# A change to a kernel

A Trainium2 kernel in Tile. Each change is traced through the code before it is run; then its result is given, and at the end why.

## The inputs

From the reference program:

~~~python
D_MODEL = 1024
BATCH = 1
SEQ = 1024
DEPTH = 1
DEC_BATCH = 1
DEC_SEQ = 1024
PAST_LEN = 128
D_MIX = D_MODEL
MLA_HEADS = 4
NOPE_DIM = 128
ROPE_DIM = 64
V_DIM = 128
QK_DIM = NOPE_DIM + ROPE_DIM
Q_LORA = 256
KV_LORA = 128
ROPE_THETA = 10000.0
Q_BLOCK = 128
MLA_WIDTH = MLA_HEADS * V_DIM
FOURIER_WIDTH = D_MIX - MLA_WIDTH
F_GROUPS = 8
F_GROUP_DIM = FOURIER_WIDTH // F_GROUPS
D_IN = Q_LORA + KV_LORA + ROPE_DIM + FOURIER_WIDTH
D_FF = int(math.ceil(8 * D_MODEL / 3 / 256) * 256)
N_MOD = 6
EPS = 1e-6
kernel_name = "hybrid_mla_fnet_adaln_encoder"
_drawn_inputs = setup_inputs
def setup_inputs(seed: int = 0) -> dict:
    key = jax.random.key(seed)
    ks = jax.random.split(key, 24)
    f32 = jnp.float32
    def nrm(k, shape, fan_in, mult=1.0):
        return jax.random.normal(k, shape, f32) * (mult * fan_in ** -0.5)
    def gain(k, shape):
        return 1.0 + 0.05 * jax.random.normal(k, shape, f32)
    return {
        "x_prompt": jax.random.normal(ks[0], (BATCH, SEQ, D_MODEL), f32),
        "x_sample": jax.random.normal(ks[1], (DEC_BATCH, DEC_SEQ, D_MODEL), f32),
        "c_prompt": jax.random.normal(ks[2], (BATCH, D_MODEL), f32),
        "c_sample": jax.random.normal(ks[3], (DEC_BATCH, D_MODEL), f32),
        "w_ada": nrm(ks[4], (DEPTH, D_MODEL, N_MOD * D_MODEL), D_MODEL, 0.5),
        "b_ada": 0.02 * jax.random.normal(ks[5], (DEPTH, N_MOD * D_MODEL), f32),
        "g_mix": gain(ks[6], (DEPTH, D_MODEL)),
        "w_in": nrm(ks[7], (DEPTH, D_MODEL, D_IN), D_MODEL),
        "g_q_lat": gain(ks[8], (DEPTH, Q_LORA)),
        "w_uq": nrm(ks[9], (DEPTH, Q_LORA, MLA_HEADS * QK_DIM), Q_LORA),
        "g_kv_lat": gain(ks[10], (DEPTH, KV_LORA)),
        "w_ukv": nrm(ks[11], (DEPTH, KV_LORA, MLA_HEADS * (NOPE_DIM + V_DIM)), KV_LORA),
        "w_four": nrm(ks[12], (DEPTH, F_GROUPS, F_GROUP_DIM, F_GROUP_DIM), F_GROUP_DIM),
        "w_out": nrm(ks[13], (DEPTH, D_MIX, D_MODEL), D_MIX),
        "g_ffn": gain(ks[14], (DEPTH, D_MODEL)),
        "w_gate": nrm(ks[15], (DEPTH, D_MODEL, D_FF), D_MODEL),
        "w_up": nrm(ks[16], (DEPTH, D_MODEL, D_FF), D_MODEL),
        "w_down": nrm(ks[17], (DEPTH, D_FF, D_MODEL), D_FF),
        "g_final": gain(ks[18], (D_MODEL,)),
    }
def setup_inputs(seed=0):
    import zlib
    import numpy as np
    out = dict(_drawn_inputs(seed))
    spreads = {}
    factors = {'b_ada': 2.799,
     'g_mix': 6.41,
     'g_q_lat': 8.0,
     'w_uq': 3.144,
     'g_kv_lat': 8.0,
     'g_ffn': 3.898}
    for name, (base, spread) in spreads.items():
        noise = np.random.default_rng([zlib.crc32(name.encode()), seed]).standard_normal(out[name].shape)
        drawn = base * np.exp(spread * noise) if base else spread * noise
        out[name] = __import__('jax').numpy.asarray(drawn.astype(out[name].dtype))
    for name, factor in factors.items():
        out[name] = (out[name] * factor).astype(out[name].dtype)
    return out
~~~

## The kernel

This version passes the check below. Parts that the changes do not touch are left out, as marked.

~~~python
import functools
import math
from contextlib import ExitStack
import numpy as np
import concourse.bass as bass
import concourse.tile as tile
from concourse import mybir
from concourse.masks import make_identity
from concourse._compat import with_exitstack
F32 = mybir.dt.float32
F32R = mybir.dt.float32r
BF16 = mybir.dt.bfloat16
# ... lines 13 to 17 left out
P = 128
D = 1024
N = 1024
NC = D // P
HEADS = 4
# ... lines 23 to 33 left out
NF = FF // P
# ... lines 35 to 47 left out
def hybrid_encoder_kernel(ctx: ExitStack, tc: tile.TileContext, a: dict):
    nc = tc.nc
    here = {}
    def rd(t):
        return t.bitcast(F32)
    def split(hi, lo, src, eng=None):
        here["a"] = nc.scalar.copy(hi, src).ins
        here["v"] = (eng or nc.vector).tensor_tensor(out=lo, in0=src, in1=rd(hi), op=ALU.subtract).ins
    def first(early, late):
        tc.add_manual_dep(late, early.name, mybir.DependencyInfo(mybir.DependencyClass.NoSync, mybir.DependencyReason.DATA),
                          reason="order")
    def behind():
        st = ExitStack()
        st.enter_context(tc.issue_after(here["a"]))
        st.enter_context(tc.issue_after(here["v"]))
        return st
    def mm3(out, lh, ll, rh, rl, first, last, cont=False):
        nc.tensor.matmul(out, lh, rh, start=first, stop=False, skip_group_check=cont)
        nc.tensor.matmul(out, lh, rl, start=False, stop=False, skip_group_check=cont)
        here["t"] = here["pe"] = nc.tensor.matmul(out, ll, rh, start=False, stop=last, skip_group_check=cont).ins
    const = ctx.enter_context(tc.tile_pool(name="const", bufs=1))
# ... lines 69 to 79 left out
    def rstd(ms, n, rest=None):
# ... lines 81 to 108 left out
    s2 = [const.tile([P, NC], F32, name=f"s2_{s}") for s in range(2)]
# ... lines 110 to 127 left out
    def sub(out, x, y, eng):
        return eng.tensor_tensor(out=out, in0=x, in1=y, op=ALU.subtract).ins
    def add(out, x, y, eng):
        eng.tensor_tensor(out=out, in0=x, in1=y, op=ALU.add)
# ... lines 132 to 153 left out
    zp = zpool.enter_context(tc.tile_pool(name="zp", bufs=1, side="right", reuse_waits="tile"))
# ... lines 155 to 161 left out
    w3 = P2.enter_context(tc.tile_pool(name="p1c", bufs=1, side="right", reuse_waits="tile"))
    with ExitStack() as st:
        p1b = st.enter_context(ExitStack())
        w2 = p1b.enter_context(tc.tile_pool(name="p1b", bufs=1, side="right", reuse_waits="tile"))
        w = st.enter_context(tc.tile_pool(name="p1", bufs=1, reuse_waits="tile"))
        pp = st.enter_context(tc.tile_pool(name="p1_ps", bufs=8, space=PSUM, reuse_waits="tile"))
# ... lines 168 to 172 left out
            return w.tile([P, 512], F32, tag="sk", name=name, bufs=3)
# ... lines 174 to 194 left out
        for tag, n, bufs in (("lq", 1024, 2), ("lq", 1024, 2), ("hl0", 2048, 1), ("gah1", 512, 1), ("hh1", 2048, 1),
                             ("eoh0", 1024, 1), ("eol0", 1024, 1), ("hl1", 2048, 1), ("gah0", 512, 1), ("sk", 512, 3),
                             ("sk", 512, 3), ("sk", 512, 3), ("eoh1", 1024, 1), ("eol1", 1024, 1), ("junk", 512, 1)):
# ... lines 198 to 216 left out
        def cols_load(g, i, *ts):
            n = 4 // len(ts)
            src = a["wada1"][g, i].rearrange("p (c n) -> p c n", n=512)
# ... lines 220 to 317 left out
                ga = [w.tile([P, 512], F32, tag=f"gah{s}", name="gah") for s in range(2)]
# ... lines 319 to 485 left out
        def z_finish(k, pz):
            mz = tiny.tile([P, 4], F32, name="mz")
            if k < 2 or k == nk - 1:
                sk = [stile("lat") for _ in range(2)]
            else:
                if k == 2:
                    st1["lat"] = w3.tile([P, 4, 512], F32, tag="hf", name="lat4", bufs=1)
                sk = [st1["lat"][:, 2 * (k % 2) + u, :] for u in range(2)]
# ... lines 494 to 543 left out
        def latents(k, u):
            s, j = pairs[k]
            ti = 4 * u + j
            sk = st1.pop(("sk", k, u))
# ... lines 548 to 576 left out
        def f_finish(k, i, pc):
# ... lines 578 to 589 left out
            if i == 0 and j == 1 and s == 1:
                po = bank()
# ... lines 592 to 652 left out
        wt.append([cols_load(0, i, wada_tile()) for i in range(2)])
# ... lines 654 to 660 left out
        wt.append([cols_load(2, i, wada_tile()) for i in range(2)])
# ... lines 662 to 790 left out
        wr = P2.enter_context(tc.tile_pool(name="praw", bufs=1, side="right", reuse_waits="tile"))
# ... lines 792 to 808 left out
        def zcos_split(s, eng=None):
# ... lines 810 to 826 left out
        def wm_half(s, g, h, pool, raw=None):
# ... lines 828 to 832 left out
            raw = wm_loads(s, g, h) if raw is None else raw
            for c in range(2):
                if h == 0:
                    split(wm[0][:, c, :], wm[1][:, c, :], raw[c])
                else:
                    nc.scalar.activation(wm[0][:, c, :], raw[c], AF.Copy, scale=cmask[:, 6:7])
                    nc.vector.scalar_tensor_tensor(out=wm[1][:, c, :], in0=raw[c], scalar=cmask[:, 6:7],
                                                   in1=rd(wm[0][:, c, :]), op0=ALU.mult, op1=ALU.subtract)
# ... lines 841 to 844 left out
        split(zxs[0], zxs[1], zx)
        z0 = zcos_split(0)
        for c in range(2):
            split(tb[0][0][:, c, :], tb[0][1][:, c, :], raws[0, c])
        st1["tables"] = here["v"], nc.scalar.copy(tcor, cor[:, :NTE]).ins
# ... lines 850 to 858 left out
        with behind():
            nyq_split()
        def first_mod():
            part = bank()
            mod2(part, scT, (0, 1), early2, 0, 1)
            mp = stile("modrow")
            nc.scalar.copy(mp, part)
# ... lines 866 to 868 left out
    S = {}
    def add_x(i):
        s, b, g = i // 8, i // 2 % 4, i % 2
        bs = slice(256 * b, 256 * b + 256)
        gs = slice(512 * g, 512 * g + 512)
        pc = tiny.tile([P, 1], F32, name="pc")
        place = nc.gpsimd.tensor_tensor(out=pc, in0=S["rr"], in1=S["rr"], op=ALU.add).ins
# ... lines 876 to 882 stand in the diff
        for i in range(2):
            nc.sync.dma_start(rd(lat[i]), lat_d[s][:, :, i, 2:4, :])
        for i in range(2):
            nc.sync.dma_start(rd(ckv[:, 4 * i : 4 * i + 4]), ckv_d[s][:, 4 * i : 4 * i + 4])
        S[s] = (lat, ckv)
    def load_q(s, b):
        ql = [e.tile([P, 2, 2, P], F32R, tag=f"ql{i}", name=f"ql{i}", bufs=2) for i in range(2)]
        for i in range(2):
            nc.sync.dma_start(rd(ql[i]), lat_d[s][:, 2 * b : 2 * b + 2, i, 0:2, :])
        S["q", s, b] = ql
    def rope_q(s, b, u, bankf):
        ql = S["q", s, b]
        ti = 2 * b + u
        us = slice(u * P, u * P + P)
        pq = bankf()
        for c in range(2):
            mm3(pq[:, :256], ql[0][:, u, c, :], ql[1][:, u, c, :], wq_h[:, c, 512:], wq_l[:, c, 512:], c == 0, c == 1)
        pv = pq[:, :256].rearrange("p (h r) -> p h r", h=HEADS)
        t1 = half("qt1").rearrange("p (k h r) -> p k h r", k=2, h=HEADS)
        cb = rc[:, ti : ti + 1, :].broadcast_to([P, HEADS, ROPE])
        sb = rs[:, ti : ti + 1, :].broadcast_to([P, HEADS, ROPE])
# ... lines 904 to 907 left out
        sk = e.tile([P, HEADS, P], F32R, tag="sk", name="qsk", bufs=2)
        nc.scalar.copy(sk[:, :, :64], t1[:, 0])
        nc.vector.tensor_tensor(out=sk[:, :, 64:], in0=t1[:, 0], in1=rd(sk[:, :, :64]), op=ALU.subtract)
        S["sk", s, b, u] = sk
    def rope_flip(s, b, u, bankf):
        sk = S.pop(("sk", s, b, u))
# ... lines 914 to 920 stand in the diff
        ql = S["q", s, b]
        pq = bankf()
        hs = slice(h * P, h * P + P)
# ... lines 924 to 934 stand in the diff
        ckv = e.tile([P, 8, 2, KVL], F32R, tag="ckv", name="ckv", bufs=1)
        ql = [e.tile([P, 2, 2, P], F32R, tag=f"ql{i}", name=f"ql{i}", bufs=2) for i in range(2)]
        rc = e.tile([P, 8, ROPE], F32, tag="rc", name="rc")
        rs = e.tile([P, 8, ROPE], F32, tag="rs", name="rs")
        S[0], S["q", 0, 0] = (lat, ckv), ql
        for i in range(2):
            last = nc.sync.dma_start(rd(ql[i]), lat_d[0][:, 0:2, i, 0:2, :]).ins
# ... lines 942 to 948 left out
        S["ld2"] = [(rd(lat[i]), lat_d[0][:, :, i, 2:4, :]) for i in range(2)]
        S["ld2"] += [(rd(ckv[:, i : i + 4]), ckv_d[0][:, i : i + 4]) for i in (0, 4)]
        return rc, rs
    E0 = ExitStack()
    e0 = E0.enter_context(tc.tile_pool(name="p3q", bufs=1, side="left", reuse_waits="tile"))
    wq_h = e0.tile([P, 2, 768], F32R, name="wq_h")
    wq_l = e0.tile([P, 2, 768], F32R, name="wq_l")
    with ExitStack() as st:
        early = st.enter_context(ExitStack())
        wa = early.enter_context(tc.tile_pool(name="p2a", bufs=1, reuse_waits="tile"))
        w = st.enter_context(tc.tile_pool(name="p2", bufs=1, side="right", reuse_waits="tile"))
        pp = st.enter_context(tc.tile_pool(name="p2_ps", bufs=1, space=PSUM, reuse_waits="tile"))
# ... lines 961 to 967 left out
        for tag, n, bufs in (("wm010", 2, 1), ("wm110", 2, 1), ("wn1", 1, 1), ("wn0", 1, 1), ("wm001", 2, 1), ("wnh", 1, 1),
                             ("B0", 2, 1), ("B1", 2, 1), ("A0", 2, 1), ("A1", 2, 1), ("wm101", 2, 1)):
# ... lines 970 to 979 left out
        def zsplit(s, zcos=None):
            zsin = [wa.tile([P, 4, NZS], F32R, tag=f"zs{i}", name=f"zsin{i}", bufs=1) for i in range(2)]
            if zcos is None:
                zcos = zcos_split(s)
            with behind() if s == 0 else ExitStack():
# ... lines 985 to 987 left out
        def dft(s):
            z = zh.pop(s)
            A = [w.tile([P, 2, 512], F32R, tag=f"A{i}", name=f"A{i}", bufs=1) for i in range(2)]
# ... lines 991 to 995 left out
            for q in (0, 2, 1) if s == 0 else (0, 1):
# ... lines 997 to 1000 left out
                pe, po = bank2("d" if q == 0 else "b"), bank2()
# ... lines 1002 to 1052 left out
        def prep_wm(s, gs, ready=None):
# ... lines 1054 to 1102 left out
        def load2(c, eng=nc.sync):
# ... lines 1104 to 1113 left out
        for s in range(2):
            for t in range(8):
                with tc.issue_after(S["ld"]) if s == 1 and t == 2 else ExitStack():
                    fourier_out(s, abn, (1, 2, 3, 0)[t % 4], t // 4)
                if s == 1 and t == 1:
# ... lines 1119 to 1122 left out
                    e = E3.enter_context(tc.tile_pool(name="p3e", bufs=1, side="left", reuse_waits="tile"))
# ... lines 1124 to 1144 left out
                if s == 0:
                    with tc.issue_after(here["st"]):
                        if t == 0:
                            nc.sync.dma_start(rd(wq_l), wq_d)
# ... lines 1149 to 1154 left out
                    if t == 5:
                        ps2 = bank2("d")
                        mod2(ps2, scT, (2, 3), chunks, 2, 7)
                        with tc.issue_after(here["st"]):
# ... lines 1159 to 1163 left out
                    if t in (5, 7):
                        c = t // 2 - 2
                        with tc.issue_after(here["ea"]), tc.issue_after(here["ed"]):
                            split(wq_h[:, c, :], wq_l[:, c, :], rd(wq_l[:, c, :]))
# ... lines 1168 to 1175 left out
                wmr = prep_loads(1, 1)
                wn1 = prep_wn(1, 1, wmr[0])
    P2.close()
    zpool.close()
# ... lines 1180 to 1186 stand in the diff
        return tl_ps.tile([P, 4, P], dt, tag="t", name=name, bufs=2)
    def out_load(s, b, u):
        r0 = (2 * b + u) * P
# ... lines 1190 to 1203 stand in the diff
        (nc.gpsimd if (s, b) == (1, 2) else nc.sync).dma_start(x2_d[s][r0 : r0 + P, :], x2)
        ms = tiny.tile([P, 2], F32, name="ms2")
        xn = pool.tile([P, D], F32, tag="xn", name="xn", bufs=1)
        sq = nc.scalar.activation(xn, x2, AF.Square, scale=1.0 / 32.0, accum_out=ms[:, 0:1]).ins
        r = rstd(ms[:, 0:1], 1)
        here["n"] = sq, nc.vector.tensor_scalar(out=xn, in0=x2, scalar1=r[:, 0:1], scalar2=None, op0=ALU.mult).ins
        S["xn", s, b, u] = xn
    def flip_h(s, b, u):
        r0 = (2 * b + u) * P
        xn = S.pop(("xn", s, b, u))
        for g in range(2):
            ht = tl.tile([P, 4, P], F32, tag="ht", name="ht", bufs=2)
            pt = tbank("pht")
            for c in range(4):
                nc.tensor.transpose(pt[:, c, :], xn[:, (4 * g + c) * P : (4 * g + c + 1) * P], ident)
            for c in range(4):
                cc = 4 * g + c
                nc.scalar.activation(ht[:, c, :], pt[:, c, :], AF.Identity,
                                     bias=sh2[s][:, cc : cc + 1], scale=s2[s][:, cc : cc + 1])
            nc.sync.dma_start(h2_d[s][:, 4 * g : 4 * g + 4, r0 : r0 + P], ht)
    def out_step(s, b, i):
# ... lines 1225 to 1235 stand in the diff
        pp = st.enter_context(tc.tile_pool(name="p3_ps", bufs=1, space=PSUM, reuse_waits="tile"))
        st.enter_context(E0)
        st.enter_context(E3)
        def scores(s, b, h, u):
            lat = S[s][0]
            qa, qp = S["qa", s, b, h], S["qp", s, b, u]
            us = slice(u * P, u * P + P)
            ps = pp.tile([P, N], F32, tag="s", name="ps_s", bufs=2)
            for g in range(2):
                gs = slice(4 * g, 4 * g + 4)
                o = ps[:, 512 * g : 512 * g + 512].rearrange("p (t q) -> p t q", t=4)
                nc.tensor.matmul(o, qa[0][:, us], lat[0][:, gs, 0, :], start=True, stop=False)
                nc.tensor.matmul(o, qa[0][:, us], lat[1][:, gs, 0, :], start=False, stop=False)
                nc.tensor.matmul(o, qa[1][:, us], lat[0][:, gs, 0, :], start=False, stop=False)
                nc.tensor.matmul(o, qp[:, h, :], lat[0][:, gs, 1, :], start=False, stop=False)
                nc.tensor.matmul(o, qp[:, h, :], lat[1][:, gs, 1, :], start=False, stop=True)
            mx = tiny.tile([P, 1], F32, name="mx")
            nb = tiny.tile([P, 1], F32, name="nb")
            sm = tiny.tile([P, 1], F32, name="sm")
            rr = tiny.tile([P, 1], F32, name="rr")
            nc.vector.tensor_reduce(out=mx, in_=ps, axis=AX.X, op=ALU.max)
# ... lines 1257 to 1263 stand in the diff
            S["p", s, b, h, u] = p
            S["rr"] = rr
        def flip_p(s, b, h, u):
            p = S.pop(("p", s, b, h, u))
# ... lines 1268 to 1271 left out
            for g in range(2):
                pt = tbank("ppt")
                for c in range(4):
                    nc.tensor.transpose(pt[:, c, :], p[:, (4 * g + c) * P : (4 * g + c + 1) * P], ident)
                split(pth[:, 4 * g : 4 * g + 4, i, :], ptl[:, 4 * g : 4 * g + 4, i, :], pt)
# ... lines 1277 to 1289 stand in the diff
            S["ga"] = e.tile([P, 512], F32, tag="gah", name="gah")
            nc.sync.dma_start(S["ga"], ga_d[32 * g + s, :].partition_broadcast(P))
        def comb_h(s, c):
            A = e.tile([P, 4, 512], F32, tag="lat00", name="hca")
# ... lines 1294 to 1296 left out
            a11, a21, a12, a22 = (A[:, i, :] for i in range(4))
            with tc.issue_after(here["p"]):
                add(B[:, 0, :], a21, a22, nc.gpsimd)
                sub(B[:, 1, :], B[:, 0, :], a11, nc.gpsimd)
                sub(B[:, 2, :], a11, a21, nc.gpsimd)
                sub(B[:, 3, :], a12, B[:, 1, :], nc.gpsimd)
                nc.gpsimd.dma_start(hc_d[s][:, c], B)
        def wv_load(s, g):
            gs = slice(512 * g, 512 * g + 512)
            raw4 = (w if s == 0 else e).tile([P, 4, 512], F32, tag=f"lat{1 - s}{g}", name="wvr4")
            for h in range(HEADS):
                raw = raw4[:, h, :]
                nc.sync.dma_start(raw, wo_d[:, h, gs])
                S["wv", h, g] = raw
        def wv_gate(i):
# ... lines 1312 to 1322 stand in the diff
                todo[0].append(lambda: gate_half(0, 0))
            todo[0].append(lambda g=g: wv_load(0, g))
# ... lines 1325 to 1338 stand in the diff
            todo[k].append(lambda i=i: add_x(i))
        for u in range(2):
            todo[60 + u].append(lambda u=u: out_load(1, 2, u))
# ... lines 1342 to 1352 stand in the diff
                s, b, h, u = items[k]
                scores(s, b, h, u)
                nxt = items[k + 8 - k % 8] if k + 8 - k % 8 < nit else None
                i = k % 8
                if nxt is not None:
# ... lines 1358 to 1365 left out
                if u == 1 and k + 1 < nit:
                    absorb_q(*items[k + 1][:3], gbank)
            if 0 <= k - 2 < nit and (k - 2) % 4 == 3:
                s, b, h, u = items[k - 2]
                values(s, b, h // 2)
                if k == nit + 1:
                    S["tail", 4], S["tail", 7] = here["v"], here["a"]
            if 0 <= k - 1 < nit:
                flip_p(*items[k - 1])
                if k == nit:
                    S["tail"] = here["a"], here["v"]
            m = k - 10
            if 0 < m <= 8 * NOUT and m % 8 == 0:
# ... lines 1379 to 1385 stand in the diff
    with ExitStack() as st:
        w = st.enter_context(tc.tile_pool(name="p5", bufs=1, reuse_waits="tile"))
        HK = (0, 5, 1, 6, 4, 3, 2)
# ... lines 1389 to 1399 stand in the diff
                k = HK[i]
                src = h2_d[s][:, HSRC[k][0] : HSRC[k][0] + 4, 512 * HSRC[k][1] : 512 * HSRC[k][1] + 512] \
                    if isinstance(HSRC[k], tuple) else hc_d[s][:, :, HSRC[k], :]
                if HSTAGE[s][i] is None:
                    raw[k] = [val() for _ in range(4)]
                    for c in range(4):
                        nc.sync.dma_start(raw[k][c], src[:, c, :])
                elif HSTAGE[s][i] == "X0":
                    raw[k] = [slot(c, "hx") for c in range(2)]
                    for c in range(2):
                        nc.sync.dma_start(raw[k][c], src[:, 2 * c : 2 * c + 2, :])
                else:
                    t = quad(HSTAGE[s][i])
                    for c in (0, 2):
                        nc.sync.dma_start(t[:, c : c + 2, :], src[:, c : c + 2, :])
# ... lines 1415 to 1417 left out
            for i in range(ahead):
# ... lines 1419 to 1421 left out
                if s == 0 and i == 0:
                    S["rgu"] = [slot(j, "rgu0") for j in range(2)]
# ... lines 1424 to 1428 left out
            for i, k in enumerate(HK):
                H[k] = [quad(f"H{k}{j}", F32R) for j in range(2)]
                for c in range(0, 4, n):
                    if HSTAGE[s][i] is None:
                        for cc in range(c, c + n):
                            with behind():
                                split(H[k][0][:, cc, :], H[k][1][:, cc, :], raw[k][cc])
                    else:
                        rk = raw[k][c // 2] if HSTAGE[s][i] == "X0" else raw[k][:, c : c + n, :]
                        with behind() if s == 1 else ExitStack():
                            split(H[k][0][:, c : c + n, :], H[k][1][:, c : c + n, :], rk)
                    if c + n == 4:
                        raw.pop(k)
                        if i in then:
                            load(then[i])
                    yield
# ... lines 1445 to 1451 stand in the diff
        def sums_w(b, out, eng):
            b11, b21, b12, b22 = b
            t3, t2, t4 = (out(i) for i in range(3))
            sub(t3, b22, b12, eng)
            sub(b12, b12, b11, eng)
            sub(t2, b22, b12, eng)
            here["s"] = sub(t4, b21, t2, eng)
            return [b11, t2, b21, t3, b12, t4, b22]
        def norm3(u, jk=None):
            x2 = S.pop(("x2", 1, 3, u))
            nc.gpsimd.dma_start(x2_d[1][(6 + u) * P : (7 + u) * P, :], x2)
            ms = tiny.tile([P, 2], F32, name="ms2")
            if jk is None:
                jk = tl.tile([P, D], BF16, tag="ht", name="jk", bufs=2)
            nc.scalar.activation(jk, x2, AF.Square, scale=1.0 / 32.0, accum_out=ms[:, 0:1])
            r = rstd(ms[:, 0:1], 1)
            return lambda: nc.vector.tensor_scalar(out=S["xn", 1, 3, u], in0=x2, scalar1=r[:, 0:1], scalar2=None, op0=ALU.mult)
        def flip2(b, xn, bankf, hts):
            for g in range(4):
                pt = bankf().rearrange("p (c u t) -> p c u t", c=2, u=2)
                for c in range(2):
                    for u in range(2):
                        nc.tensor.transpose(pt[:, c, u, :], xn[u][:, (2 * g + c) * P : (2 * g + c + 1) * P], ident)
                ht = hts(g).rearrange("p (c t) -> p c t", c=2)
                for c in range(2):
                    cc = 2 * g + c
                    nc.scalar.activation(ht[:, c, :], pt[:, c].rearrange("p u t -> p (u t)"), AF.Identity,
                                         bias=sh2[1][:, cc : cc + 1], scale=s2[1][:, cc : cc + 1])
                nc.sync.dma_start(h2_d[1][:, 2 * g : 2 * g + 2, 256 * b : 256 * b + 256], ht)
        H = {}
        xb = tail.enter_context(tc.tile_pool(name="p4x", bufs=1, side="right", reuse_waits="tile"))
        prep = prep_h(H, 0, 2)
        next(prep)
        r, wc = S.pop("rgu"), quad("H41")
        after_a, after_v = S.pop("tail")
        with tc.issue_after(after_a), tc.issue_after(after_v):
            next(prep)
            next(prep)
            first(here["a"], S.pop(("tail", 5)))
            first(here["v"], S.pop(("tail", 6)))
            first(here["v"], S.pop(("tail", 2)))
            first(here["v"], S["tail", 4])
            first(here["a"], S.pop(("tail", 7)))
        with tc.issue_after(S.pop(("tail", 4))):
            w0 = sums_w([r[i // 2][:, i % 2, :] for i in range(4)], lambda i: wc[:, i, :], nc.vector)
            first(here["s"], S["tail", 3])
            with tc.issue_after(S.pop(("tail", 3))):
                next(prep)
                next(prep)
        S["jk3"] = wc[:, 3, :]
        r = wc = None
        norm2(1, 2, 1, xb)
        def prep_step(n):
# ... lines 1505 to 1522 stand in the diff
            return pp.tile([P, 512], F32, tag="b", name="bank")
        def val():
            return w5.tile([P, 512], F32, tag="v", name="val", bufs=VALS)
        def hl(v):
            h = w5.tile([P, 512], F32R, tag="wh", name="wh", bufs=8)
            if "gf" not in S:
                S["gf"] = w5.tile([P, D], F32, name="gf")
                w5.tile([P, 2, 512], F32, tag="ga", name="tdb", bufs=1)
            l = w5.tile([P, 512], F32R, tag="wl", name="wl", bufs=8)
            split(h, l, v)
# ... lines 1533 to 1537 left out
        for s in range(2):
            def combos(n, first=False, ahead=0):
                f = order[n]
                if first and n == 1:
                    b = [val() for _ in range(4)]
                    for i, t in enumerate(b):
                        nc.sync.dma_start(t, a["wgu"][i // 2, f][:, 4 * (i % 2) : 4 * (i % 2) + 4, :].rearrange("p c m -> p (c m)"))
                    return b
                r = [slot(turn[0] + ahead + i, "rgu") for i in range(2)]
# ... lines 1547 to 1551 left out
            def comb_h(s, c):
                a11, a21, a12, a22 = (val() for _ in range(4))
                for t, e, u in ((a11, 0, 0), (a21, 0, 1), (a12, 4, 0), (a22, 4, 1)):
                    nc.sync.dma_start(t, h2_d[s][:, c + e, 512 * u : 512 * u + 512])
                sb = val()
                add(a22, a21, a22, nc.gpsimd)
                sub(sb, a22, a11, nc.gpsimd)
                sub(a21, a11, a21, nc.gpsimd)
                sub(a12, a12, sb, nc.gpsimd)
                for i, t in enumerate((a22, sb, a21, a12)):
                    nc.gpsimd.dma_start(hc_d[s][:, c, i, :], t)
            def down_combos(f):
# ... lines 1564 to 1566 left out
                r2 = slice((f + NF // 2) * P, (f + NF // 2) * P + P)
# ... lines 1568 to 1577 left out
                sub(b12, b22, b12, nc.gpsimd)
                nc.gpsimd.dma_start(t_d[3, f], b12)
                sub(b21, b21, t2, nc.gpsimd)
                nc.gpsimd.dma_start(t_d[0, f], b21)
            def prod(ps, k, wt, first):
                wh, wl = wt
                for c in range(4):
                    cs = slice(c * P, c * P + P)
                    mm3(ps, wh[:, cs], wl[:, cs], H[k][0][:, c, :], H[k][1][:, c, :], first and c == 0, c == 3, not first)
            def store_s(k, fi, v, eng):
                eng.dma_start(s_d[s][k, fi], v)
            def put_s(fi, A):
                a11, a12, a21, a22 = A[0, 0], A[0, 1], A[1, 0], A[1, 1]
# ... lines 1591 to 1594 left out
                add(v1, a21, a22, nc.gpsimd)
                store_s(4, fi, v1, nc.gpsimd)
                sub(a21, a11, a21, nc.gpsimd)
                store_s(6, fi, a21, nc.gpsimd)
                v2 = val()
                sub(v2, v1, a11, nc.gpsimd)
                store_s(5, fi, v2, nc.gpsimd)
                v4 = val()
                sub(v4, a12, v2, nc.gpsimd)
                store_s(2, fi, v4, nc.gpsimd)
            if s == 0:
                wts = [hl(w0[i]) for i in range(4)]
                with behind():
# ... lines 1608 to 1611 left out
            A = {}
            late = None
            for n, f in enumerate(order):
                cur, nxt = wts, []
                src = combos(n + 1, s == 0 and n == 0) if n + 1 < NF else None
                if late is not None:
# ... lines 1618 to 1622 left out
                        comb_h(1, n // 4 - 1) if n >= 5 else None
                def step(j, ps, k, first, src=src):
                    prod(ps, k, cur[j], first)
                    if s == 0 and n == 0:
                        if j == 0:
                            cur.extend(hl(v) for v in w0[4:])
                            w0.clear()
                            S["n3"] = norm3(1, S.pop("jk3").bitcast(BF16))
                        if j < 3:
                            with behind():
                                for _ in range(2):
                                    next(prep, None)
                            if j == 1:
                                with behind():
                                    S.pop("n3")()
                            return
                        if j == 3:
                            src = S["w1"] = sums_w(src, lambda i: val(), nc.vector)
                        src = S["w1"]
                        for i in ((), (), (), (0, 1), (2, 3), (4,), (5, 6))[j]:
                            nxt.append(hl(src[i]))
                        if j == 6:
                            flip2(3, [S.pop(("xn", 1, 3, u)) for u in range(2)], bank, lambda g: val())
                    elif s == 1 and n == 0:
                        if j == 2:
                            with tc.issue_after(here["u2"]):
                                S["w1"] = sums_w(src, lambda i: val(), nc.vector)
                        with behind(), tc.issue_after(here["c"]) if j > 1 else ExitStack():
                            for i in ((), (), (0,), (1, 2), (3,), (4,), (5, 6))[j]:
                                nxt.append(hl(S["w1"][i]))
                        if j == 6:
                            S.pop("w1")
                    elif src is not None:
                        nxt.append(hl(src[j]))
                    if s == 0 and n == 1 and j == 2:
                        S.pop("w1", None)
                def pend():
                    if pending:
                        with behind():
                            pending.pop(0)()
# ... lines 1663 to 1665 left out
                here["c"] = nc.scalar.copy(p1, x).ins
# ... lines 1667 to 1689 left out
                if n % 2 == 1:
                    late = (n // 2, A)
                    A = {}
# ... lines 1693 to 1861 left out
            H = Hn
# ... lines 1863 to 1869 left out
    slots = _slots()
# ... lines 1871 to 1911 left out
    slots = _slots()
# ... lines 1913 to 1961 left out
~~~

## The check

Each version is built for the chip and then run in the instruction-level simulator with its race detector on. The run must end, and the outputs must be finite and agree with the reference within bounds. A version can fail by a data race, a semaphore race, a deadlock, NaN or inf, wrong values, a read of memory that it has not written, or a refusal by the build. The simulator fills memory that was never written with NaN and refuses most reads of bytes that still belong to an earlier tile. Tile gives a tile its slot at its first write; tiles of one tag take their slots in the order in which the code first writes them, while other ready work may be reordered; a deadlock over slots is found when the kernel is built.

## Change 1, to the kernel above

~~~diff
--- before.py
+++ after.py
@@ -876,7 +876,7 @@
         with tc.issue_after(place):
             nc.gpsimd.dma_start(fo_d[s][bs, gs], xs[s][bs, gs], accum_op=ALU.add)
     def half(name):
-        return e.tile([P, 512], F32, tag="hv", name=name, bufs=2)
+        return e.tile([P, 512], F32, tag="hv", name=name, bufs=1)
     def load_seq(s, lp=None):
         lat = [(e if s == 0 else lp).tile([P, 8, 2, P], F32R, tag=f"lat{s}{i}", name=f"lat{s}{i}") for i in range(2)]
         ckv = e.tile([P, 8, 2, KVL], F32R, tag="ckv", name="ckv", bufs=1)
@@ -914,7 +914,7 @@
         pt = bankf("pqt", F32R)
         for h in range(HEADS):
             nc.tensor.transpose(pt[:, h, :], sk[:, h, :], identr)
-        qp = e.tile([P, HEADS, P], F32R, tag="qp", name="qp", bufs=4)
+        qp = e.tile([P, HEADS, P], F32R, tag="qp", name="qp", bufs=3)
         nc.scalar.copy(qp, rd(pt))
         S["qp", s, b, u] = qp
     def absorb_q(s, b, h, bankf):
@@ -924,11 +924,11 @@
         for c in range(2):
             mm3(pq[:, :256].rearrange("p (u q) -> p u q", u=2), wq_h[:, c, hs], wq_l[:, c, hs], ql[0][:, :, c, :], ql[1][:, :, c, :],
                 c == 0, c == 1)
-        qa = [e.tile([P, 256], F32R, tag=f"qa{i}", name=f"qa{i}", bufs=3) for i in range(2)]
+        qa = [e.tile([P, 256], F32R, tag=f"qa{i}", name=f"qa{i}", bufs=2) for i in range(2)]
         split(qa[0], qa[1], pq[:, :256])
         S["qa", s, b, h] = qa
     def stage3_loads():
-        for tag, n, bufs in (("qp", 512, 4), ("hv", 512, 2), ("sk", 512, 2), ("gah", 512, 1), ("qa0", 256, 3), ("qa1", 256, 3),
+        for tag, n, bufs in (("qp", 512, 3), ("hv", 512, 1), ("sk", 512, 2), ("gah", 512, 1), ("qa0", 256, 2), ("qa1", 256, 2),
                              ("ckv", 2048, 1), ("ql0", 512, 2), ("ql1", 512, 2), ("rc", 512, 1), ("rs", 512, 1)):
             e.tile([P, n], F32, tag=tag, name=tag, bufs=bufs)
         lat = [e.tile([P, 8, 2, P], F32R, tag=f"lat0{i}", name=f"lat0{i}") for i in range(2)]
@@ -1180,7 +1180,7 @@
     tail = ExitStack()
     tl = tail.enter_context(tc.tile_pool(name="p4", bufs=1, side="right", reuse_waits="tile"))
     tl_ps = tail.enter_context(tc.tile_pool(name="p4_ps", bufs=1, space=PSUM, side="right", reuse_waits="tile"))
-    wv = [tl.tile([P, HEADS, D], F32R, tag=f"wv{i}", name=f"wv{i}") for i in range(2)]
+    wv = [tl.tile([P, 7, 2, 512], F32R, tag=f"wv{i}", name=f"wv{i}") for i in range(2)]
     def gbank():
         return tl_ps.tile([P, 512], F32, tag="g", name="gb", bufs=2)
     def tbank(name, dt=F32):
@@ -1190,14 +1190,55 @@
         x2 = tl.tile([P, D], F32, tag="x2", name="x2", bufs=2)
         nc.sync.dma_start(x2, fo_d[s][r0 : r0 + P, :])
         S["x2", s, b, u] = x2
-    def out_proj(s, b, u, g):
-        o, x2 = S["o", s, b], S["x2", s, b, u]
-        us = slice(u * P, u * P + P)
-        gs = slice(512 * g, 512 * g + 512)
+    PROD = ("m1", "m2", "m6", "m5", "m3", "m7", "m4")
+    WEIGHT = {"m1": 0, "m2": 1, "m3": 2, "m5": 3, "m6": 4, "m7": 5, "m4": 6}
+    def part(name, bufs=1):
+        return [tl.tile([P, 2, P], F32R, tag=f"{name}{i}", name=f"{name}{i}", bufs=bufs) for i in range(2)]
+    def rest(name):
+        return tl.tile([P, 2, P], F32, tag=name, name=name, bufs=1)
+    def low(t, src, eng):
+        here["a"] = nc.scalar.copy(t[0], src).ins
+        eng.tensor_tensor(out=t[1], in0=src, in1=rd(t[0]), op=ALU.subtract)
+    def left_half(s, b, po):
+        f = S["f", s, b] = {"a21": rest("fa"), "s3": rest("fs")}
+        o = S["o", s, b] = {"m1": part("oa")}
+        nc.scalar.copy(f["a21"], po[:, :, 1, :])
+        split(*o["m1"], po[:, :, 0, :])
+        sub(f["s3"], po[:, :, 0, :], f["a21"], nc.vector)
+    def right_half(s, b, po):
+        f, o = S["f", s, b], S["o", s, b]
+        for k, u in (("m2", 0), ("m4", 1)):
+            o[k] = part(("ob", "oc")[u])
+            split(*o[k], po[:, :, u, :])
+        s2, s4 = rest("ft"), rest("fu")
+        sub(s2, po[:, :, 1, :], f["s3"], nc.vector)
+        add(f["a21"], f["a21"], po[:, :, 1, :], nc.vector)
+        sub(s4, po[:, :, 0, :], s2, nc.vector)
+        for k, v in (("m6", s2), ("m5", f["a21"]), ("m3", s4)):
+            o[k] = part(f"o{k}")
+            low(o[k], v, nc.gpsimd)
+    def out_proj(s, b, i):
+        k = PROD[i]
+        o, x = S["o", s, b], [S.get(("x2", s, b, u)) for u in range(2)]
+        lh, ll = o.pop(k)
+        wi = WEIGHT[k]
         pm = gbank()
-        for h in range(HEADS):
-            mm3(pm, o[0][:, h, us], o[1][:, h, us], wv[0][:, h, gs], wv[1][:, h, gs], h == 0, h == HEADS - 1)
-        here["v"] = nc.vector.tensor_tensor(out=x2[:, gs], in0=x2[:, gs], in1=pm, op=ALU.add).ins
+        for c in range(2):
+            mm3(pm, lh[:, c, :], ll[:, c, :], wv[0][:, wi, c, :], wv[1][:, wi, c, :], c == 0, c == 1)
+        if k == "m1":
+            S["u"] = tl.tile([P, 512], F32, tag="u", name="u", bufs=1)
+            nc.scalar.copy(S["u"], pm)
+            o["m7"] = part("oa")
+            low(o["m7"], S.pop(("f", s, b))["s3"], nc.gpsimd)
+        def to(u, g, v, eng=None):
+            t = x[u][:, 512 * g : 512 * g + 512]
+            here["v" if eng is None else "p"] = (eng or nc.vector).tensor_tensor(out=t, in0=t, in1=v, op=ALU.add).ins
+        for u, g in {"m1": ((0, 0),), "m2": ((0, 0),), "m5": ((0, 1), (1, 1)), "m3": ((0, 1),), "m4": ((1, 0),)}.get(k, ()):
+            to(u, g, pm)
+        if k in ("m6", "m7"):
+            here["v"] = nc.vector.tensor_tensor(out=S["u"], in0=S["u"], in1=pm, op=ALU.add).ins
+            for u, g in ((0, 1),) if k == "m6" else ((1, 0), (1, 1)):
+                to(u, g, S["u"], nc.gpsimd)
     def norm2(s, b, u, pool):
         r0 = (2 * b + u) * P
         x2 = S.pop(("x2", s, b, u))
@@ -1225,11 +1266,11 @@
         if i == 0:
             out_load(s, b, 0)
             out_load(s, b, 1)
-        if i % 2 == 0:
-            out_proj(s, b, i // 4, i // 2 % 2)
-        if i in (2, 6):
-            norm2(s, b, i // 4, tl)
-        if i == 4:
+        if i < 7:
+            out_proj(s, b, i)
+        if i in (4, 6):
+            norm2(s, b, i // 2 - 2, tl)
+        if i == 6:
             flip_h(s, b, 0)
     with ExitStack() as st:
         w = st.enter_context(tc.tile_pool(name="p3", bufs=1, side="right", reuse_waits="tile"))
@@ -1257,7 +1298,7 @@
             ins = nc.vector.tensor_scalar(out=nb, in0=mx, scalar1=-SCALE, scalar2=None, op0=ALU.mult).ins
             if "late" in S:
                 first(ins, S.pop("late"))
-            p = w.tile([P, N], F32, tag="p", name="p", bufs=3)
+            p = w.tile([P, N], F32, tag="p", name="p", bufs=2)
             nc.scalar.activation(p, ps, AF.Exp, bias=nb, scale=SCALE, accum_out=sm)
             nc.vector.reciprocal(rr, sm)
             nc.vector.tensor_scalar(out=p, in0=p, scalar1=rr[:, 0:1], scalar2=None, op0=ALU.mult)
@@ -1277,13 +1318,10 @@
         def values(s, b, j):
             ckv = S[s][1]
             pth, ptl = (t.rearrange("p c i q -> p c (i q)") for t in S.pop(("pt", s, b, j)))
-            if j == 0:
-                S["o", s, b] = [tl.tile([P, HEADS, 256], F32R, tag=f"o{i}", name=f"o{i}b{s}{b}", bufs=3) for i in range(2)]
-            o = S["o", s, b]
             po = gbank()
             for c in range(8):
                 mm3(po, ckv[:, c, 0, :], ckv[:, c, 1, :], pth[:, c], ptl[:, c], c == 0, c == 7)
-            split(o[0][:, 2 * j : 2 * j + 2, :], o[1][:, 2 * j : 2 * j + 2, :], po.rearrange("p (h q) -> p h q", h=2))
+            (left_half, right_half)[j](s, b, po.rearrange("p (h u q) -> p h u q", h=2, u=2))
         items = [(s, b, h, u) for s in range(2) for b in range(4) for h in range(HEADS) for u in range(2)]
         nit = len(items)
         def gate_half(s, g):
@@ -1312,11 +1350,16 @@
             h, g = i % 4, i // 4
             with tc.issue_after(here["p"]):
                 nc.gpsimd.tensor_tensor(out=S["wv", h, g], in0=S["wv", h, g], in1=S["ga"], op=ALU.mult)
-        def wv_split(i):
-            h, g = i % 4, i // 4
-            gs = slice(512 * g, 512 * g + 512)
-            with behind():
-                split(wv[0][:, h, gs], wv[1][:, h, gs], S.pop(("wv", h, g)))
+        def wv_split(k, blk):
+            wi = WEIGHT[k]
+            for c in range(2):
+                with behind():
+                    split(wv[0][:, wi, c, :], wv[1][:, wi, c, :], S["wv", 2 * (blk // 2) + c, blk % 2])
+        def wv_sum(out, x, y):
+            for c in range(2):
+                o, x_, y_ = (S["wv", 2 * (blk // 2) + c, blk % 2] for blk in (out, x, y))
+                with tc.issue_after(here["p"]):
+                    here["p"] = sub(o, x_, y_, nc.gpsimd)
         todo = {k: [] for k in range(nit)}
         for g in range(2):
             if g == 0:
@@ -1325,14 +1368,16 @@
             if g == 0:
                 todo[33].append(lambda: gate_half(1, 0))
             todo[33 + g].append(lambda g=g: wv_load(1, g))
-        for i in range(8):
-            todo[39 + i // 2 + i // 4].append(lambda i=i: wv_split(i))
-            todo[37 + i // 4 * 4].append(lambda i=i: wv_gate(i))
-            todo[5 + i // 4 * 4].append(lambda i=i: wv_gate(i))
-            if i == 3:
-                todo[6].append(lambda: gate_half(0, 1))
-                todo[38].append(lambda: gate_half(1, 1))
-            todo[6 + i // 2 + 2 * (i // 4)].append(lambda i=i: wv_split(i))
+        for q, k0 in enumerate((4, 36)):
+            for i in range(8):
+                todo[k0 + i // 4].append(lambda i=i: wv_gate(i))
+                if i == 3:
+                    todo[k0].append(lambda q=q: gate_half(q, 1))
+            for d, k, blk in ((2, "m1", 0), (3, "m2", 2), (4, "m3", 3), (6, "m6", 3), (7, "m5", 0), (8, "m7", 1), (9, "m4", 2)):
+                todo[k0 + d].append(lambda k=k, blk=blk: wv_split(k, blk))
+                for e_, out, x, y in ((2, 0, 1, 0), (4, 1, 3, 1), (4, 3, 3, 0), (6, 2, 2, 3)):
+                    if e_ == d:
+                        todo[k0 + d].append(lambda out=out, x=x, y=y: wv_sum(out, x, y))
         for c, k in enumerate((49, 53, 57, 61)):
             todo[k].append(lambda c=c: comb_h(0, c))
         for i, k in enumerate((6, 8, 10, 12, 17, 18, 19, 25, 26, 27, 33, 34, 35, 41, 42, 43)):
@@ -1342,11 +1387,10 @@
         for k in range(nit + 4):
             if k >= nit:
                 i = k - nit
-                out_proj(1, 2, i // 2, i % 2)
+                for j in ((0, 1), (2, 3), (4,), (5, 6))[i]:
+                    out_proj(1, 2, j)
                 S["tail", i] = here["v"]
                 if i == 2:
-                    first(S["tail", 4], here["v"])
-                if i == 1:
                     norm2(1, 2, 0, tl)
                     S["tail", 5], S["tail", 6] = here["n"]
             if k < nit:
@@ -1379,7 +1423,7 @@
                 flip_h(*divmod(m // 8 - 1, 4), 1)
             if 0 <= m < 8 * NOUT:
                 out_step(*divmod(m // 8, 4), m % 8)
-                if m % 8 in (2, 6) and k + 1 < nit:
+                if m % 8 in (4, 6) and k + 1 < nit:
                     S["late"] = here["n"][1]
             for f in todo.get(k, ()):
                 f()
@@ -1389,11 +1433,12 @@
         HSRC = {0: (0, 0), 1: (4, 0), 3: (4, 1), 4: 0, 5: 1, 6: 2, 2: 3}
         HSTAGE = (("H20", "H21", "H30", "H31", "H20", "H21", "X0"), ("H20", "H21", "H30", "H31", "H30", "H20", None))
         def quad(tag, dt=F32):
-            return w.tile([P, 4, 512], dt, tag=tag, name=tag, bufs=1)
+            return (S["w6"] if tag[:2] == "H6" else w).tile([P, 4, 512], dt, tag=tag, name=tag, bufs=1)
         def slot(i, name="draw"):
             return w.tile([P, 2, 512], F32, tag=f"X{i % 4}", name=name, bufs=1)
         for tag in ("H20", "X0", "X1", "H21", "H30", "H31", "H00", "H41", "H01", "H50", "H51", "H10", "H11", "H40", "H60", "H61"):
-            quad(tag) if tag[0] == "H" else [slot(2 * int(tag[1]) + i) for i in range(2)]
+            if tag[:2] != "H6":
+                quad(tag) if tag[0] == "H" else [slot(2 * int(tag[1]) + i) for i in range(2)]
         def prep_h(H, s, n):
             raw = {}
             def load(i):
@@ -1445,7 +1490,7 @@
         def x3_load():
             for u in range(2):
                 xn = slot(2 + u, "xn3").rearrange("p a b -> p (a b)")
-                x2 = tl.tile([P, D], F32, tag="o0", name="x3", bufs=3) if u == 0 else xn
+                x2 = xn
                 nc.sync.dma_start(x2, fo_d[1][(6 + u) * P : (7 + u) * P, :])
                 S["x2", 1, 3, u] = x2
                 S["xn", 1, 3, u] = xn
@@ -1505,18 +1550,21 @@
             with tc.issue_after(here["v"]):
                 for _ in range(n):
                     next(prep, None)
-        for n in range(4):
-            out_proj(1, 3, n // 2, n % 2)
-            if n == 1:
+        for n in range(7):
+            out_proj(1, 3, n)
+            if n == 4:
                 norm3(0)()
-            prep_step((2, 0, 0, 0)[n])
-            if n == 1:
+            prep_step((0, 2, 0, 0, 0, 0, 0)[n])
+            if n == 4:
                 hts = quad("H40")
                 flip2(2, [S.pop(("xn", 1, 2, u)) for u in range(2)], lambda: tbank("pht").rearrange("p a b -> p (a b)"),
                       lambda g: hts[:, g, :])
                 hts = None
         tail.close()
         tail.close()
+        S["w6"] = st.enter_context(tc.tile_pool(name="p5c", bufs=1, reuse_waits="tile"))
+        for i in range(2):
+            quad(f"H6{i}")
         w5 = st.enter_context(tc.tile_pool(name="p5b", bufs=1, side="right", reuse_waits="tile"))
         pp = st.enter_context(tc.tile_pool(name="p5_ps", bufs=8, space=PSUM, reuse_waits="tile"))
         def bank():
~~~

### Trace

1. Hunks in order.
   - `half` (tag `hv`) goes from 2 to 1 buffers, `qp` from 4 to 3, `qa0/qa1` from 3 to 2, and the reservations in `stage3_loads` follow.
   - `wv[i]` grows from 4×1024 to 7×2×512 columns.
   - `out_proj` becomes seven products. New single-buffer tags are `oa`, `ob`, `oc`, `om6`, `om5`, `om3` (pairs 0/1), `fa`, `fs`, `ft`, `fu` and `u`.
   - `out_step` runs products at i = 0..6, `norm2` at 4 and 6, and `flip_h` at 6.
   - `p` goes from 3 to 2 buffers. `values` hands `po` to `left_half` or `right_half`.
   - `wv_sum` is new; `wv_split` and its entries in the todo table are rewritten.
   - The drain loop issues products (0,1), (2,3), (4), (5,6).
   - `H60/H61` move to pool `p5c`, `x3_load` uses only X slots, and `out_proj(1, 3, n)` runs seven times.

2. Small buffers. `absorb_q(*items[k + 1][:3])` runs at u = 1 after `scores`, so only the current and next `qa` are live, and two suffice. For `p`, iteration k writes p(k) and then `flip_p` reads p(k-1), so two are live at once and two suffice. In the printed rope code `t1 = half("qt1")` holds 2·4·64 = 512 columns, a whole tile; lines 904 to 907 are left out. For `qp`, the placement of `rope_flip` lies in left-out lines 1358 to 1365, so no fault is shown there.

3. Weights. With blocks b11=0, b12=1, b21=2, b22=3:
   - d=2 splits b11 for m1, then block 0 = b12-b11 = t1.
   - d=3 splits b21 for m2.
   - d=4 splits b22 for m3, then block 1 = b22-b12 = t3 and block 3 = b22-t1 = t2.
   - d=6 splits t2 for m6, then block 2 = b21-t2.
   - d=7, 8, 9 split t1, t3 and b21-t2 for m5, m7 and m4.

   In each bucket the split is appended before the sum, so each product gets its intended factor.

4. Left factors.
   - `left_half` gives a11, a21 and s3 = a11-a21.
   - `right_half` gives s2 = a22-s3, s1 = a21+a22 and s4 = a12-s2.
   - `u` is m1, then +m6 (added to c12), then +m7 (added to c21 and c22). m2 goes to c11, m5 to c12 and c22, m3 to c12.
   - m4 goes to c21 with the sign already in its weight.

   These are the seven-product identities, so the values are right. In these functions the GpSimd operands are `s2`, `s4`, `fa`, `fs`, `u`, the factor tiles and the `x2` tiles, all SBUF. The PSUM reads stay on ScalarE and VectorE, which agrees with the Trainium skill's "PSUM — Partial Sum Buffer" (GpSimd has no PSUM access).

5. Space. The `wv` pair adds 2·(28672-16384) = 24576 bytes. The old `o0/o1` gave back 2·3·4096 = 24576. New factors take 12·1024 + 4·1024 + 2048 = 18432. Reductions give 4096 (`p`), 2048 (`hv`), 2048 (`qp`) and 2048 (`qa`). The net is +8192 bytes. The pool totals cannot be formed from the printed lines, so no refusal is shown.

6. `xn`, one buffer. At i = 6 `norm2(s,b,1)` stands before `flip_h(s,b,0)`. Does the new xn wait on a later read? The transposes of the old xn need only `tbank` and a finished xn, not the new norm. They can be scheduled first, and the norm's first write follows them. No cycle closes here.

7. Timing of an ordinary block B. `values` runs at k = 8B+5 (left) and 8B+9 (right), and `out_step` covers k = 8B+10 to 8B+16. For B = 0:
   - m1 is split into `oa` at k = 5.
   - m1 is multiplied at k = 10, and `o["m7"] = part("oa")` is written there.
   - Block 1's `left_half` comes at k = 13 and wants `oa`, still held by m7 until k = 15.

   Does that hang? Its `po` keeps one of two `g` banks. The other serves the products at 13, 14 and 15, after which `oa` is free. Block 1's right half comes at k = 17, after m4 at k = 16. A middle block such as B = 3 has the same offsets (37, 39, 40, 41). The delay resolves.

8. Last blocks. `nit` = 2·4·4·2 = 64. Block 6 is (1,2). Its products are not in `out_step` but in `out_proj(1, 2, j)` at k = 64 (m1, m2), 65 (m6, m5), 66 (m3) and 67 (m7, m4). Its halves were written at k = 53 and 57. Block 7 is (1,3): items[59] = (1,3,1,1), so `left_half` runs at k = 61; items[63] puts `right_half` at k = 65, after m6 and m5 in code. Its products come only after the loop, in `for n in range(7): out_proj(1, 3, n)`.

9. Code order of first writes on tag `oa0`, one buffer: m1 of block 6 (k = 53), m1 of block 7 (k = 61), m7 of block 6 (k = 64), m7 of block 7. The ordinary order is now inverted: block 7's m1 stands ahead of block 6's m7. Can the third tile get the slot? It needs block 7's m1 released, whose last reader is `mm3` in `out_proj(1, 3, 0)`. That matmul writes a `gbank` tile, later on tag `g` than the tiles of block 6's m7 and m4. Block 6's m7 matmul, the first write of its `g` tile, reads the `oa` tile still waiting. So m7(6) needs the slot of m1(7), and m1(7)'s matmul must stand behind m7(6)'s. The cycle is closed.

10. Does another order for `oa` escape? If m7(6) took `oa` first, m1(7)'s split would keep `po`(7, left) in one `g` bank until m7(6) is multiplied. `po`(7, right) at k = 65 takes the other bank. It is held by the split into `oc`, which waits for m4(6) at k = 67. Then m3(6), m7(6) and m4(6) have no `g` bank. This order is stuck as well.

11. `fs` has a like tie. `fs`(7) at k = 61 must wait for `low(o["m7"], ...["s3"])` of block 6, which waits for `oa`; meanwhile `left_half`(7) has not finished reading `po`. The old code had `o{i}` with three buffers and kept blocks 6 and 7 side by side. Nothing printed now does so.

12. Remaining places. `H60/H61` are first made after `tail.close()`, and `prep` order HK puts k = 6 fifth. Whether a step reaches it earlier depends on the amount issued: the printed steps before that point are few. No earlier fault shows.

13. Weighing: the algebra and operand placement hold, and the space total is open. The slot cycle at the end of the attention loop depends on fixed code order and single buffers, so it is met on every schedule and should be found when the kernel is built. The forecast is a deadlock over `oa` and the `g` banks.

Verdict before the run: it deadlocks (chance of passing: 7 in 100).

### Result

The version deadlocked.

~~~text
DeadlockException: Deadlock detected!
Tile oa0_8069 (needed by I-8071, InstTensorCopy from kernel.py::1200) is waiting for a slot of tag 'oa0' (without tag= or offset=, a tile's tag is its name) of pool 'p4' (bufs=1); all of that tag's slots are held by oa0_7957.
Tile fs_7956 (needed by I-7962, InstTensorTensor from kernel.py::129) is waiting for a slot of tag 'fs' (without tag= or offset=, a tile's tag is its name) of pool 'p4' (bufs=1); all of that tag's slots are held by fs_7409.
Tile gb_8164 (needed by I-8165, InstMatmult from kernel.py::65) is waiting for a slot of tag 'g' of pool 'p4_ps' (bufs=2); all of that tag's slots are held by gb_7930, gb_8114.
Tile oc0_8143 (needed by I-8145, InstTensorCopy from kernel.py::54) is waiting for a slot of tag 'oc0' (without tag= or offset=, a tile's tag is its name) of pool 'p4' (bufs=1); all of that tag's slots are held by oc0_7712.
Tile H21_8271 (needed by I-8272, InstDMACopy from kernel.py::1459) is waiting for a slot of tag 'H21' (without tag= or offset=, a tile's tag is its name) of pool 'p5' (bufs=1); all of that tag's slots are held by H21_8242.
Tile hx_8501 (needed by I-8503, InstDMACopy from kernel.py::1455) is waiting for a slot of tag 'X0' of pool 'p5' (bufs=1); all of that tag's slots are held by rgu0_8234.
Tile hx_8502 (needed by I-8504, InstDMACopy from kernel.py::1455) is waiting for a slot of tag 'X1' of pool 'p5' (bufs=1); all of that tag's slots are held by rgu0_8235.
Tile rgu_8830 (needed by I-8832, InstDMACopy from kernel.py::1597) is waiting for a slot of tag 'X2' of pool 'p5' (bufs=1); all of that tag's slots are held by xn3_8238.
Tile rgu_8831 (needed by I-8833, InstDMACopy from kernel.py::1597) is waiting for a slot of tag 'X3' of pool 'p5' (bufs=1); all of that tag's slots are held by xn3_8240.
If the tiles on a line above must be live at the same time, raise bufs= for their tag or give some of them another tag.
  line 2005, in kernel: with _tile.TileContext(nc) as tc:
~~~

## Trying a fix

Steps 9 and 11: `oa0_8069` is block 6's m7, `oa0_7957` block 7's m1; `fs_7956`, `gb_7930`, `gb_8114` and `oc0_8143` follow. The repair needs a free home for m7: `ob`, emptied by m2 and next wanted at k = 65, costs no bytes.

~~~diff
--- before.py
+++ after.py
@@ -1229,5 +1229,6 @@
             S["u"] = tl.tile([P, 512], F32, tag="u", name="u", bufs=1)
             nc.scalar.copy(S["u"], pm)
-            o["m7"] = part("oa")
+        if k == "m2":
+            o["m7"] = part("ob")
             low(o["m7"], S.pop(("f", s, b))["s3"], nc.gpsimd)
         def to(u, g, v, eng=None):
~~~

Tag `oa` then carries only m1, so block 7 waits just for block 6's m1 product. Block 6's m7 follows m2 into `ob`, frees `fs`, and the left `po` leaves its bank. The right `po` keeps one bank until m7 and m4; the other bank serves m6, m5, m3, m7 and m4. No byte is added. Remaining risks are the manual order of the drain and faults hidden after the loop, such as `p5c` space or values. Chance of passing: 70 in 100.

The patched version passed the check.

The run, not on a chip, confirms that with m7 in `ob` no deadlock over slots is left and that the outputs agree. One sentence of the try is inexact: m6 and m5 stand before the right `po` in code and on tag `g`; only m3, m7 and m4 come after it and must use the other bank. The patch cures the fault, and all seven products and single buffers stay. It gives up an early m7: its `low` now follows m2's product, and block 7's m2 factor waits for block 6's m7. By the slot order a second buffer for `oa` would be another place for m7. It was not run, it costs 2048 bytes per partition, and whether they fit is not shown.

## Why change 1 failed

The rule comes from the message and the stated slot order: when all of a tag's slots are held, a tile waits until an earlier tile of its tag is released, so one buffer cannot serve a tag when the earlier tile's last reader cannot run before the waiter has its slot. A last reader that is only later in the code, as with `xn` in step 6, closes no cycle, since ready work may be reordered. Before the change, `o0` and `o1` had three buffers and no second value was made inside `out_proj`, so blocks 6 and 7 could lie side by side.

On a chip. The build stops while the instructions are being ordered, so no program exists and nothing reaches a chip.

The trace in hindsight. Step 9 decided it, with the `oa` order m1(6), m1(7), m7(6); steps 10 and 11 match the `g`, `oc` and `fs` lines of the message, though step 10's premise of m7(6) taking `oa` first did not occur.

Step 12 is false: "HK puts k = 6 fifth". In `HK = (0, 5, 1, 6, 4, 3, 2)` it is fourth. Its doubt about an early `H60` rested partly on left-out yields. The failing run settles it: `S["w6"]` is set only after `tail.close()`, so an earlier `quad("H60")` would have stopped the tracing of the kernel on a missing key, but the run went on to the scheduler's deadlock.

The space doubt of step 5 is closed by the run: the patched version changes no tile size and adds no tag or buffer, and it passed. The `qp` doubt of step 2 rested on left-out lines; the patched version keeps three `qp` buffers and passed.

To carry over. When a change adds a value to a tag or takes buffers from it, list that tag's first writes in code order through the drain rounds that end the loop and the code after it, where the last blocks may be delayed. Check that each holder's last reader needs no tile or bank that cannot be had before the waiter has its slot.
